# A change to a kernel

A Trainium2 kernel in raw Bass. Each change is traced through the code before it is run; then its result is given, and at the end why.

## The inputs

From the reference program:

~~~python
D_MODEL = 2048
BATCH = 1
SEQ = 256
DEPTH = 1
N_META = 16
BLOCK_Q = 128
ROPE_THETA = 500000.0
EPS = 1e-6
N_DIFF_HEADS = 8
DIFF_HEAD_DIM = 64
DIFF_V_DIM = 2 * DIFF_HEAD_DIM
DIFF_ROT_DIM = DIFF_HEAD_DIM // 4
N_FOX_HEADS = 8
FOX_HEAD_DIM = 128
N_BRANCH = 2
DIFF_QK_W = N_DIFF_HEADS * 2 * DIFF_HEAD_DIM
DIFF_V_W = N_DIFF_HEADS * DIFF_V_DIM
FOX_W = N_FOX_HEADS * FOX_HEAD_DIM
W_IN_SPLITS = (DIFF_QK_W, DIFF_QK_W, DIFF_V_W, FOX_W, FOX_W, FOX_W, N_FOX_HEADS, D_MODEL, D_MODEL)
W_IN_COLS = sum(W_IN_SPLITS)
PEER_HEADS = 8
PEER_N_KEYS = 128
PEER_N_EXPERTS = PEER_N_KEYS * PEER_N_KEYS
PEER_KEY_DIM = 128
PEER_HALF = PEER_KEY_DIM // 2
PEER_TOPK = 16
PEER_CHUNK = 128
kernel_name = 'hybrid_diff_fox_peer_meta'
_drawn_inputs = setup_inputs
def setup_inputs(seed: int = 0) -> dict:
    key = jax.random.key(seed)
    ks = jax.random.split(key, 24)
    f32 = jnp.float32
    nrm = lambda k, shape, sc: jax.random.normal(k, shape, f32) * sc
    L_ = DEPTH
    return {
        'x': nrm(ks[0], (BATCH, SEQ, D_MODEL), 1.0),
        'meta_tokens': nrm(ks[1], (N_META, D_MODEL), 1.0),
        'norm_mix_g': 1.0 + nrm(ks[2], (L_, D_MODEL), 0.02),
        'w_in': nrm(ks[3], (L_, D_MODEL, W_IN_COLS), D_MODEL ** -0.5),
        'b_forget': 2.0 + nrm(ks[4], (L_, N_FOX_HEADS), 0.5),
        'b_gate': nrm(ks[5], (L_, N_BRANCH, D_MODEL), 0.02),
        'diff_q_norm_g': 1.0 + nrm(ks[6], (L_, DIFF_HEAD_DIM), 0.02),
        'diff_k_norm_g': 1.0 + nrm(ks[7], (L_, DIFF_HEAD_DIM), 0.02),
        'fox_q_norm_g': 1.0 + nrm(ks[8], (L_, FOX_HEAD_DIM), 0.02),
        'fox_k_norm_g': 1.0 + nrm(ks[9], (L_, FOX_HEAD_DIM), 0.02),
        'lambda_q1': nrm(ks[10], (L_, DIFF_HEAD_DIM), 0.1),
        'lambda_k1': nrm(ks[11], (L_, DIFF_HEAD_DIM), 0.1),
        'lambda_q2': nrm(ks[12], (L_, DIFF_HEAD_DIM), 0.1),
        'lambda_k2': nrm(ks[13], (L_, DIFF_HEAD_DIM), 0.1),
        'diff_subln_g': 1.0 + nrm(ks[14], (L_, DIFF_V_DIM), 0.02),
        'w_branch_diff': nrm(ks[15], (L_, DIFF_V_W, D_MODEL), DIFF_V_W ** -0.5),
        'w_branch_fox': nrm(ks[16], (L_, FOX_W, D_MODEL), FOX_W ** -0.5),
        'w_out': nrm(ks[17], (L_, D_MODEL, D_MODEL), D_MODEL ** -0.5),
        'norm_peer_g': 1.0 + nrm(ks[18], (L_, D_MODEL), 0.02),
        'peer_w_query': nrm(ks[19], (L_, D_MODEL, PEER_HEADS * PEER_KEY_DIM), D_MODEL ** -0.5),
        'peer_sub_keys': nrm(ks[20], (L_, PEER_HEADS, 2, PEER_N_KEYS, PEER_HALF), PEER_HALF ** -0.5),
        'peer_expert_u': nrm(ks[21], (L_, PEER_N_EXPERTS, D_MODEL), D_MODEL ** -0.5),
        'peer_expert_v': nrm(ks[22], (L_, PEER_N_EXPERTS, D_MODEL), PEER_HEADS ** -0.5),
    }
def setup_inputs(seed=0):
    import zlib
    import numpy as np
    out = dict(_drawn_inputs(seed))
    spreads = {}
    factors = {'b_gate': 5.61,
     'diff_q_norm_g': 3.004,
     'diff_k_norm_g': 3.153,
     'fox_q_norm_g': 17.527,
     'fox_k_norm_g': 18.597,
     'lambda_q1': 6.328,
     'diff_subln_g': 9.302,
     'norm_peer_g': 11.389}
    for name, (base, spread) in spreads.items():
        noise = np.random.default_rng([zlib.crc32(name.encode()), seed]).standard_normal(out[name].shape)
        drawn = base * np.exp(spread * noise) if base else spread * noise
        out[name] = __import__('jax').numpy.asarray(drawn.astype(out[name].dtype))
    for name, factor in factors.items():
        out[name] = (out[name] * factor).astype(out[name].dtype)
    return out
~~~

## The kernel

This version passes the check below. Parts that the changes do not touch are left out, as marked.

~~~python
import numpy as np
from contextlib import ExitStack
import concourse.bass as bass
from concourse import mybir
F32 = mybir.dt.float32
F32R = mybir.dt.float32r
U32 = mybir.dt.uint32
BF16 = mybir.dt.bfloat16
ACT = mybir.ActivationFunctionType
ALU = mybir.AluOpType
AX = mybir.AxisListType
ds = bass.ds
P = 128
D = 2048
KC = D // P
META = 16
T = 256
L = META + T
HEADS = 8
PER_HEAD = 10
# ... lines 21 to 33 left out
B_W_IN = HEADS * PER_HEAD
# ... lines 35 to 37 left out
F_QUERY = F_OUT + B_OUT
F_U = F_QUERY + B_QUERY
F_V = F_U + B_U
# ... lines 41 to 46 stand in the diff
KEYS = (META + P, META + 2 * P)
SC_W = sum(KEYS)
PT_W = 2 * P + META + P + META
WF_LO, WF_W = 32, 32 + HEADS
CONSTS = [("mean2048", P), ("eps", 1), ("rope_cos", T + L), ("rope_sin", T + L), ("mask", SC_W), ("mean64", P),
          ("mean128", P), ("ident", P), ("one", 1),
# ... lines 53 to 57 left out
    at, out = 0, {}
# ... lines 59 to 62 left out
def shape_constants():
    at, width = columns(CONSTS)
    c = np.zeros((P, width), np.float32)
# ... lines 66 to 72 left out
    cc, ss = np.ones((P, L), np.float32), np.zeros((P, L), np.float32)
# ... lines 74 to 93 left out
def spread(ap, dim, n):
    shape = list(ap.shape)
    shape[dim] = n
    return ap.broadcast_to(shape)
class Chain:
    def __init__(self, eng, sem):
        self.eng, self.sem, self.base, self.n = eng, sem, 0, 0
# ... lines 101 to 109 left out
    def enter(self, i, per_turn, first=0):
        self.start = self.base + self.n - first * per_turn
# ... lines 112 to 115 left out
def hybrid_layer(nc, stream, u_cols, u_rows, v_rows, x_t, params, consts, h1_rows, gates_at, cum_at, out):
    with ExitStack() as ctx:
        def sb(name, cols, dt=F32):
# ... lines 119 to 124 stand in the diff
        whi = sb("whi", 4 * HALF, F32R)
        wlo = sb("wlo", 2 * HALF, F32R)
        small = sb("small", 1472)
        psum = ctx.enter_context(nc.psum_tensor("psum", [P, 8 * 512], F32))
        def bank(b, a=0, w=512):
            return psum[:, b * 512 + a:b * 512 + a + w]
        class Region:
            def __init__(self, a, b):
                self.a, self.b, self.first = a, b, a
            def take(self, w):
                a = self.a
                self.a += w
                assert self.a <= self.b, (self.a, self.b)
                return arena[:, a:a + w]
            def again(self):
                return Region(self.first, self.b)
            def sub(self, w):
                a = self.a
                self.take(w)
                return Region(a, a + w)
        MID = NK * T // 2
# ... lines 146 to 151 stand in the diff
        scal = low.take(16)
        r_low = low.sub(MID - low.a)
        r_work = high.sub(NK * T - MID - c_w - P - 2 * HEADS * T)
# ... lines 155 to 157 left out
        C = {n: c_sb[:, a:a + w] for n, (a, w) in c_at.items()}
# ... lines 159 to 161 left out
        gates = r_gates.again().take(2 * KC * T).rearrange("p (g t) -> p g t", g=2 * KC)
        oT = r_o.again().take(2 * HEADS * T).rearrange("p (h j t) -> p h j t", h=HEADS, j=2)
        w0 = r_work.again()
# ... lines 165 to 168 left out
        x_sq = r_gates.again().take(KC * L).rearrange("p (n k t) -> p n k t", n=4, k=KC // 4)
        wf_all = whi[:, HALF:HALF + WF_W * KC].rearrange("p (k c) -> p k c", c=WF_W)
        wf_hi, wf_pad, wf_lo = wf_all[:, :, 0:HEADS], wf_all[:, :, HEADS:WF_LO], wf_all[:, :, WF_LO:WF_W]
# ... lines 172 to 184 stand in the diff
        prob = [w1.take(SC_W) for _ in range(2)] + [small[:, 2 * T + L:2 * T + L + SC_W]]
# ... lines 186 to 193 stand in the diff
        h1T = w2.take(KC * T).rearrange("p (k t) -> p k t", k=KC)
        br = [w2.take(T) for _ in range(2)]
        h2 = merged
        rows = r_o.again().take(2 * D)
        w3 = r_gates.again()
# ... lines 199 to 232 left out
        acc = got[2]
        x_rows = psum[:, 4 * 512:4 * 512 + D]
        x_twice = h1T[:, 0:KC // 2, :].rearrange("p k t -> p (k t)").rearrange("p (k r t) -> p k r t", r=2, t=TS)
# ... lines 236 to 242 stand in the diff
        x_both = xr[:, 0:2 * KC * L].rearrange("p (z k t) -> p k z t", z=2, k=KC)
        y_both = xr[:, 0:2 * KC * T].rearrange("p (z k t) -> p k z t", z=2, k=KC)
        yhi, ylo = (xr[:, n * KC * T:(n + 1) * KC * T].rearrange("p (k t) -> p k t", k=KC) for n in range(2))
# ... lines 246 to 283 left out
        h1_low, h1_high, res, low_rows = arena[:, D:2 * D], arena[:, 2 * D:3 * D], got[0], got[1]
        U_BANKS = (0, 1, 2, 3)
        def score_bank(h, c):
            return bank(2 + c, h % 2 * 2 * NK, 2 * NK)
        def f(ap):
            return ap.bitcast(F32)
        block_landed = [sem(f"block_landed{s}") for s in range(3)]
        landed = [sem(f"half_landed{s}") for s in range(4)]
        hi_done, lo_done, half_done = sem("hi_done"), sem("lo_done"), sem("half_multiplied")
        bank_free = sem("bank_free")
        low_copied, low_added = sem("x_lo_half_copied"), sem("x_lo_half_added")
        loaded, x_loaded = sem("constants_loaded"), [sem(f"x_loaded{n}") for n in range(4)]
        first_loaded, params_loaded, sums_done = sem("first_constants_loaded"), sem("params_loaded"), sem("sums_done")
        wf_split, wf_rest = sem("forget_weights_hi"), sem("forget_weights_lo")
# ... lines 298 to 303 stand in the diff
        forget_abs, cum_done, cum_stored, cum_moved, lam_dots, lam_exp = (
            sem("forget_abs"), sem("cum_done"), sem("cum_stored"), sem("cum_moved"), sem("lambda_dots"),
            sem("lambda_exp"))
        dve_s, act_s = sem("vector_chain"), sem("scalar_chain")
        head_ms, head_std, head_normed = sem("head_mean_square"), sem("head_std"), sem("head_normed")
        rot_done, roped = sem("rope_swapped"), sem("roped")
# ... lines 310 to 332 left out
        o_ms, o_std_done, heads_normed = sem("head_out_mean_square"), sem("head_out_std"), sem("head_out_normed")
# ... lines 334 to 337 left out
        def hi_half(act, base, k):
            s = k % 4
            act.wait_ge(landed[s], base * 4 + 16 * (k // 4 + 1))
            nc.scalar.activation(whi[:, s * HALF:(s + 1) * HALF], raw[:, s * HALF:(s + 1) * HALF],
                                 ACT.Copy).then_inc(hi_done, 1)
        def lo_half(dve, base, k):
            s = k % 4
            dve.wait_ge(hi_done, base + k + 1)
            nc.vector.tensor_tensor(wlo[:, k % 2 * HALF:(k % 2 + 1) * HALF], raw[:, s * HALF:(s + 1) * HALF],
                                    f(whi[:, s * HALF:(s + 1) * HALF]), ALU.subtract).then_inc(lo_done, 1)
        def hi_block(act, b):
            act.wait_ge(block_landed[b % 3], 16 * (b // 3 + (b % 3 == 2)))
            parts = 2 if b == B_U + B_V - 1 else 1
            for z in range(parts):
                at = slice(z * HALF, D if parts == 1 else (z + 1) * HALF)
                nc.scalar.activation(whi[:, b % 2 * D + at.start:b % 2 * D + at.stop], slots[b % 3][:, at],
                                     ACT.Copy).then_inc(hi_done, 2 // parts)
        def lo_block(dve, b):
# ... lines 356 to 359 left out
            if split:
                for z in range(2):
                    if z:
                        dve.wait_ge(hi_done, 2 * F_U + 2 * b + 2)
                    nc.vector.tensor_tensor(lows[b % 2][:, z], *(t[:, z] for t in halves), ALU.subtract).then_inc(lo_done, 1)
            else:
                nc.vector.tensor_tensor(lows[b % 2], *halves, ALU.subtract).then_inc(lo_done, 2)
        @block.sync
        def _(sp):
# ... lines 369 to 385 left out
            sp.dma_start(c_sb[:, FIRST_CONSTS:], consts[:, FIRST_CONSTS:]).then_inc(loaded, 16)
# ... lines 387 to 438 left out
        def _(pe):
            mm = nc.tensor.matmul
# ... lines 441 to 468 left out
            def pair_block(base, k, b_free, b, both, hi, split=None):
                pe.wait_ge(bank_free, b_free)
                first, second = {}, {}
                if split is not None:
                    first, second = ({a - c: split + n + 1 for n, (a, _) in enumerate(PIECES) if c <= a < c + 8}
                                     for c in (0, 8))
                pair_half(base, k, b, both[0:8], hi[0:8], True, False, first)
                pair_half(base, k + 1, b, both[8:16], hi[8:16], False, True, second)
            def mul_block(base, k, b_free, acc, hi, lo, split=None):
                pe.wait_ge(bank_free, b_free)
                first, second = {}, {}
                if split is not None:
                    first, second = ({a - c: split + n + 1 for n, (a, b) in enumerate(PIECES) if c <= a < c + 8}
                                     for c in (0, 8))
                mul_half(base, k, acc, hi[0:8], lo[0:8], True, False, first)
# ... lines 484 to 486 left out
            def factor_and_forget():
                pe.wait_ge(first_loaded, 16)
                pe.wait_ge(sums_done, 1)
                for n in range(4):
                    last = mm(bank(7, 0, L), C["mean2048"], x_sq[:, 0, n, :], start=n == 0, stop=n == 3)
                last.then_inc(ms_done, 1)
                pe.wait_ge(wf_rest, 1)
                for k in range(KC):
                    mm(psum[0:WF_W, 6 * 512:6 * 512 + L], wf_all[:, k, :], xhi[:, k, :], start=k == 0, stop=k == KC - 1,
                       skip_group_check=True)
                    last = mm(psum[0:HEADS, 6 * 512:6 * 512 + L], wf_hi[:, k, :], xlo[:, k, :], start=False, stop=k == KC - 1,
                              skip_group_check=True)
                last.then_inc(forget_ps, 1)
                pe.wait_ge(loaded, 16)
# ... lines 501 to 509 stand in the diff
                    if wide:
                        mul_block(i * 20, 2 * p, i * PER_HEAD + p + 1, bank(p % 2, 0, L), *kv)
                    else:
                        pair_block(i * 20, 2 * p, i * PER_HEAD + p + 1, p % 2, *qg, 0 if first and p == 0 else None)
# ... lines 514 to 527 stand in the diff
                            for c, b in enumerate((3, 6)):
                                r = slice(64 * c, 64 * c + 64)
                                last = mm(bank(b, n * KEYS[0], keys), piece("dq", n * P, P)[r], piece("dk", 0, keys)[r],
                                          start=True, stop=True)
                        last.then_inc(scored, 1)
                    if p == 6:
                        pe.wait_ge(head_normed, i * 2 + 2)
                        for n, keys in enumerate(KEYS):
                            last = mm(bank(4, n * KEYS[0], keys), piece("fq", n * P, P), piece("fk", 0, keys),
                                      start=True, stop=True)
                        last.then_inc(scored, 1)
                    if p in (5, 6):
                        j, b = p - 5, (7, 5)[p - 5]
                        pe.wait_ge(bank_free, i * PER_HEAD + p + 2)
# ... lines 542 to 545 left out
                    if p in (7, 8):
# ... lines 547 to 556 left out
                        last = nc.tensor.transpose(psum[0:META, a:a + P], src[:, KEYS[0] + 2 * P:SC_W], C["ident"])
                        last.then_inc(pt_done, 1)
                    if p in (8, 9):
                        j = p - 8
                        pe.wait_ge(pt_ready, i * 2 + j + 1)
# ... lines 562 to 568 stand in the diff
                        mm(bank(2, j * T + T - META, META), v[j][:, 2 * P:3 * P], pT[j][:, T + META + P:PT_W],
                           start=False, stop=True).then_inc(pv_done, 1)
            head(0, True)
# ... lines 572 to 574 left out
            def branch_block(i, q, split):
                pe.wait_ge(bank_free, i * 2 + (F_BRANCH + q + 1))
# ... lines 577 to 590 left out
            mm(bank(7, 0, T), C["mean2048"], h2_sq[:, 0, :], start=True, stop=False)
            for k in range(SUMMED, KC):
                pe.wait_ge(sq_done, 4 + k + 1)
                last = mm(bank(7, 0, T), C["mean2048"], h2_sq[:, k, :], start=False, stop=k == KC - 1)
            last.then_inc(ms_done, 1)
            def h1_to_rows(b, at, first, end):
                for k in range(first, end):
                    last = nc.tensor.transpose(bank(at, (k - first) * P, P), h1T[:, k, b * P:(b + 1) * P], C["ident"])
                last.then_inc(rows_ps, 1)
            pe.wait_ge(bank_free, 2 + F_QUERY)
# ... lines 601 to 606 left out
            def head_scores(h):
                pe.wait_ge(bank_free, 2 + F_QUERY + h + 1)
# ... lines 609 to 627 left out
            def low(q, c):
                return lows[q % 2][:, c // 8, c % 8 * P:(c % 8 + 1) * P]
            def expert_block(base, b, q):
# ... lines 631 to 633 left out
                else:
                    pe.wait_ge(bank_free, base + b + 1 - (2 if b > 3 else 0))
# ... lines 636 to 651 left out
            def value_block(base, c, first, idle=None, residual=None):
# ... lines 653 to 662 left out
                if first:
                    pe.wait_ge(bank_free, F_V)
                part(0, 0, psum, Whi[q][:, 0:P], False, first, False)
                if first:
                    pe.wait_ge(bank_free, 2 + F_V)
# ... lines 668 to 719 left out
        def _(act):
# ... lines 721 to 723 left out
            act.nop().then_inc(bank_free, 2)
# ... lines 725 to 739 left out
            def token_factor():
                act.wait_ge(params_loaded, 16)
                A(wf_hi, wf, ACT.Copy)
                A(wf_pad.rearrange("p k (r h) -> p k r h", h=HEADS), spread(wf.unsqueeze(2), 2, WF_LO // HEADS - 1),
                  ACT.Copy).then_inc(wf_split, 1)
# ... lines 745 to 747 left out
            def forget_gates():
                A(fg[3][0:HEADS, :], psum[WF_LO:WF_W, 6 * 512:6 * 512 + L], ACT.Copy).then_inc(forget_low, 1)
                act.wait_ge(lam_dots, 1)
                A(scal[:, 4:6], scal[:, 2:4], ACT.Exp).then_inc(lam_exp, 1)
                act.wait_ge(forget_abs, 1)
                ch.link(A(fg[2][0:HEADS, :], fg[1][0:HEADS, :], ACT.Exp))
                A(fg[3][0:HEADS, :], fg[2][0:HEADS, :], ACT.Ln, bias=C["one"][0:HEADS, 0:1]).then_inc(forget_e, 1)
                act.wait_ge(padding_set, 1)
            names = ["dq", "dk", "fq", "fk"]
            def head(i, first):
                for p in range(PER_HEAD):
                    if p == 9:
                        act.wait_ge(half_done, i * 20 + 2 * p + 1)
                        hi_half(act, i * 20, 2 * p + 4)
                        A(sm[:, 18:19], C["eps"], ACT.Sqrt)
                    act.wait_ge(half_done, i * 20 + 2 * p + 2)
                    if p in (0, 2):
                        at, n = QK_AT[names[p]]
                        A(qk_raw[:, at:at + n], bank(p % 2, T, T), ACT.Copy).then_inc(low_copied, 1)
                    elif p > 5:
                        g = i * 4 + (p - 6)
                        A(gates[:, ds(g, 1), :].rearrange("p a t -> p (a t)"), bank(p % 2, T, T), ACT.Copy
                          ).then_inc(low_copied, 1)
                    if p == 9:
                        act.wait_ge(o_ms, i + 1)
                        A(o_std, bank(7, 0, T), ACT.Sqrt, bias=eps).then_inc(o_std_done, 1)
                    if first and p == 0:
                        token_factor()
                    elif not (first and p == 1):
# ... lines 777 to 799 stand in the diff
                        at, n = QK_AT[q]
                        A(qk_std[:, at:at + n], bank(2, 0 if p == 2 else T, T), ACT.Sqrt, bias=eps)
# ... lines 802 to 807 stand in the diff
                        A(v[j][0:META, 2 * P:3 * P], psum[0:META, b * 512 + 2 * P:b * 512 + 3 * P], ACT.Copy)
                        A(v[j][:, 0:2 * P], bank(b, 0, 2 * P), ACT.Copy).then_inc(v_ready, 1)
                        for c in ((0, 1), (2,))[j]:
                            act.wait_ge(masked, i * 3 + c + 1)
                            for n, keys in enumerate(KEYS):
                                s = prob[c][:, n * KEYS[0]:n * KEYS[0] + keys]
                                last = A(s, s, ACT.Exp, scale=-1.0, bias=neg_max[:, 2 * c + n:2 * c + n + 1],
                                         accum_out=zsum[:, 2 * c + n:2 * c + n + 1])
                            last.then_inc(exped, 1)
                    if p in (8, 9):
# ... lines 818 to 824 stand in the diff
            with act.Fori(1, HEADS) as i:
                head(i, False)
            act.wait_ge(o_ready, 2 * HEADS + 1)
            for a, b in PIECES:
                if a == HEADS:
                    act.wait_ge(heads_normed, HEADS)
                A(yhi[:, a:b, :], oT[:, a % HEADS:a % HEADS + b - a, 0 if a >= HEADS else 1, :],
                  ACT.Copy).then_inc(split_hi, 1)
# ... lines 833 to 837 left out
            def branch_low(i, m):
                q, j = m // 2, m % 2
                act.wait_ge(bank_free, i * 2 + (F_BRANCH + q + 2))
                A(br[j], bank(2 * (1 - j) + q, T, T), ACT.Copy).then_inc(low_copied, 1)
            def branch_hi(i, m):
                act.wait_ge(half_done, i * 4 + (2 * F_BRANCH + m + 1))
                branch_low(i, m)
                hi_half(act, i * 4 + 2 * F_BRANCH, m + 4)
# ... lines 846 to 856 left out
            for a, b in PIECES:
# ... lines 858 to 860 left out
                act.wait_ge(bank_free, 2 + F_BRANCH + b)
                A(yhi[:, a:b, :], merged[:, a:b, :], ACT.Copy).then_inc(split_hi, 1)
            hi_half(act, last * 4 + 2 * F_BRANCH, 7)
            A(scal[:, 8:9], C["one"][:, 0:1], ACT.Sqrt)
            with act.Fori(0, B_OUT // 2) as i:
                for q in range(2):
                    for j in range(2):
                        act.wait_ge(half_done, i * 4 + (2 * F_OUT + 2 * q + j + 1))
                        if j:
                            act.wait_ge(bank_free, i * 2 + (F_OUT + q + 3))
# ... lines 871 to 876 left out
            A(rows[:, D + HALF:2 * D], bank(0, 0, HALF), ACT.Copy).then_inc(rows_act, 1)
            for a, b in PIECES:
                act.wait_ge(normed, b)
                A(zhi[:, a:b], h2[:, a:b, :].rearrange("p k (g t) -> p k g t", t=TS), ACT.Copy).then_inc(split_hi, 1)
            act.wait_ge(rows_ps, 3)
            A(rows[:, 0:D], bank(2, 0, D), ACT.Copy)
            A(rows[:, D:D + HALF], bank(6, 0, HALF), ACT.Copy).then_inc(rows_act, 1)
# ... lines 884 to 886 left out
            A(x_twice, spread(h2[:, :, TD:T].unsqueeze(2), 2, 2), ACT.Copy).then_inc(x_doubled, 1)
# ... lines 888 to 896 left out
            def route_scores(t):
                act.wait_ge(scores_sb, t // 2 + 1)
                act.wait_ge(sc_taken, t + 1)
                A(sc, st[:, t // 2, 1 - t % 2, :, :], ACT.Copy).then_inc(sc_ready, 1)
# ... lines 901 to 903 left out
            for q in range(B_QUERY):
                act.wait_ge(half_done, 2 * F_QUERY + 2 * q + 2)
                A(qT[:, q, :], bank(q % 2, T, T), ACT.Copy).then_inc(low_copied, 1)
# ... lines 907 to 921 left out
            def gelu(n):
                act.wait_ge(bank_free, F_U + n + 3)
# ... lines 924 to 930 left out
            def weight_hi(chunk, q):
                act.wait_ge(scaled, chunk + 1)
                A(Whi[q], one_weight(chunk), ACT.Copy)
                A(Wagain[q], one_weight(chunk)[:, P:TD], ACT.Copy).then_inc(w_hi, 1)
            for n in range(B_U):
# ... lines 936 to 942 left out
                A(one_weight(n), bank(U_BANKS[n % 4], TD, TD), ACT.Copy).then_inc(low_part, 1)
# ... lines 944 to 958 left out
            for j in range(2):
                act.wait_ge(low_products, j + 1)
                A(low_rows[0:TS, j * HALF:(j + 1) * HALF], psum[TS:P, 2048 + j * HALF:2048 + (j + 1) * HALF],
                  ACT.Copy).then_inc(low_sb, 1)
            for n in range(4):
                act.wait_ge(last_products, n + 1)
                A(arena[:, n * 512:(n + 1) * 512], bank(n), ACT.Copy).then_inc(out_sb, 1)
# ... lines 966 to 970 left out
        def _(pool):
# ... lines 972 to 975 left out
            nc.gpsimd.memset(padded, 0.0).then_inc(padding_set, 1)
            nc.gpsimd.memset(zeros, 0.0).then_inc(zero_set, 1)
# ... lines 978 to 985 stand in the diff
                               allow_slow_non_contiguous=True).then_inc(cum_moved, 16)
            def mask_head(h):
# ... lines 988 to 994 stand in the diff
                    pool.wait_ge(mask_keys, 2 * h + n + 1)
                    last = nc.gpsimd.tensor_scalar(fox_mask[:, at], fox_mask[:, at],
                                                   cum_queries[:, n * HEADS + h:n * HEADS + h + 1], None, ALU.add)
# ... lines 998 to 1001 left out
            for h in range(HEADS):
                pool.wait_ge(o_ready, 2 * h + 1)
                pool.dma_start(blank[:, h * width:(h + 1) * width].rearrange("p (a n) -> p a n", n=P),
# ... lines 1005 to 1011 stand in the diff
                    pool.wait_ge(bank_free, h * PER_HEAD + p + 3)
                    nc.gpsimd.tensor_tensor(g, g, factor_q, ALU.mult).then_inc(gates_scaled, 1)
            pool.wait_ge(zeroed, 16 * HEADS)
            every = gates_at.rearrange("p c t -> (p c t)").unsqueeze(1)
# ... lines 1016 to 1061 left out
        def _(dve):
# ... lines 1063 to 1078 left out
            def square_sum():
                V.tensor_tensor(x_sq[:, 0], x_sq[:, 0], x_sq[:, 2], ALU.add).then_inc(sums_done, 1)
                dve.wait_ge(wf_split, 1)
                V.tensor_tensor(wf_lo, wf, f(wf_hi), ALU.subtract).then_inc(wf_rest, 1)
# ... lines 1083 to 1097 left out
            def forget_gates():
                z, a_, e_, l_ = (fg[n][0:HEADS, :] for n in range(4))
                dve.wait_ge(forget_low, 1)
                ch.link(V.tensor_tensor(z, psum[0:HEADS, 6 * 512:6 * 512 + L], l_, ALU.add))
                ch.link(V.tensor_tensor(z, z, factor[0:HEADS, :], ALU.mult))
                ch.link(V.tensor_scalar(z, z, C["b_forget"][0:HEADS, :], None, ALU.add))
                ch.link(V.tensor_scalar(a_, z, -1.0, None, ALU.mult))
                V.tensor_tensor(a_, a_, z, ALU.min).then_inc(forget_abs, 1)
                dve.wait_ge(lam_exp, 1)
                ch.link(V.tensor_tensor(scal[:, 6:7], scal[:, 4:5], scal[:, 5:6], ALU.subtract))
                ch.link(V.tensor_scalar(neg_lam, scal[:, 6:7], -1.0, -LAM_INIT, ALU.mult, ALU.add))
                dve.wait_ge(forget_e, 1)
                ch.link(V.tensor_scalar(z, z, 0.0, None, ALU.min))
                ch.link(V.tensor_tensor(z, z, l_, ALU.subtract))
                dve.wait_ge(loaded, 16)
                V.tensor_tensor_scan(e_, C["one"][0:HEADS, :].broadcast_to([HEADS, L]), z, 0.0, ALU.mult,
                                     ALU.add).then_inc(cum_done, 1)
                dve.wait_ge(padding_set, 1)
            def head(i, first):
# ... lines 1117 to 1128 left out
                def evict(p):
                    if p in PAIRS:
                        dve.wait_ge(low_copied, i * len(PAIRS) + (PAIRS.index(p) + 1))
                        if p < 4:
                            at = QK_AT["dq" if p == 0 else "fq"][0]
                            into = qk_raw[:, at:at + T]
                        else:
                            into = gates[:, ds(i * 4 + (p - 6), 1), :].rearrange("p a t -> p (a t)")
                        V.tensor_tensor(into, bank(p % 2, 0, T), into, ALU.add).then_inc(bank_free, 1)
                        if p < 4:
                            dve.wait_ge(bank_free, i * PER_HEAD + p + 3)
                            V.tensor_tensor(into, into, factor_q, ALU.mult).then_inc(low_added, 1)
                    else:
                        at = QK_AT["dk" if p == 1 else "fk"][0]
                        into = qk_raw[:, at:at + L] if p < 4 else vT[p - 4]
                        V.tensor_tensor(into, bank(p % 2, 0, L), factor, ALU.mult).then_inc(bank_free, 1)
                for p in range(PER_HEAD):
                    for j in range(2):
                        dve.wait_ge(half_done, i * 20 + 2 * p + j + 1)
                        if first and (p, j) == (1, 1):
# ... lines 1149 to 1151 left out
                        if first and p < 2:
# ... lines 1153 to 1157 left out
                                token_factor()
                                evict(0)
                            if (p, j) == (1, 1):
# ... lines 1161 to 1166 stand in the diff
                        if (p, j) == (3, 1):
                            normed_piece("dq")
                            normed_piece("dk").then_inc(head_normed, 1)
                        if (p, j) == (4, 1):
                            dve.wait_ge(head_normed, i * 2 + 1)
                            ch.link(V.tensor_tensor(rope_b, qk[:, 0:T + L], C["rope_cos"], ALU.mult))
                            dve.wait_ge(rot_done, i + 1)
                            ch.link(V.tensor_tensor(rope_a, rope_a, C["rope_sin"], ALU.mult))
                            V.tensor_tensor(qk[:, 0:T + L], rope_b, rope_a, ALU.add).then_inc(roped, 1)
                        if (p, j) == (5, 0):
                            dve.wait_ge(head_std, i * 2 + 2)
                            ch.link(V.reciprocal(qk_std[:, T + L:QK_W], qk_std[:, T + L:QK_W]))
                        if (p, j) == (5, 1):
                            normed_piece("fq")
                            normed_piece("fk").then_inc(head_normed, 1)
                            dve.wait_ge(scored, 1)
                            dve.wait_ge(scored, i * 2 + 1)
                            mask_max(0, 3, C["mask"])
                        if (p, j) == (6, 0):
                            mask_max(1, 6, C["mask"])
                        if (p, j) == (6, 1):
# ... lines 1188 to 1190 left out
                            mask_max(2, 4, fox_mask)
# ... lines 1192 to 1231 left out
            def piece_lo(src, n, count):
                a, b = PIECES[n]
                dve.wait_ge(split_hi, count + n + 1)
                V.tensor_tensor(ylo[:, a:b, :], src, f(yhi[:, a:b, :]), ALU.subtract).then_inc(split_lo, 1)
# ... lines 1236 to 1238 left out
            def merge_product(i, q, j):
                dve.wait_ge(half_done, i * 4 + (2 * F_BRANCH + 2 * q + j + 1))
                if j == 0:
                    lo_half(dve, i * 4 + 2 * F_BRANCH, 2 * q + 2)
                    dve.wait_ge(sig_done, i * 2 + q + 1)
                    dve.wait_ge(bank_free, i * 2 + (F_BRANCH + q + 2))
# ... lines 1245 to 1248 left out
            def merge_sum(i, q):
                V.tensor_tensor(merged[:, ds(i * 2 + q, 1), :].rearrange("p a t -> p (a t)"), br[0], br[1],
                                ALU.add).then_inc(bank_free, 1)
# ... lines 1252 to 1265 left out
            for n, (a, b) in enumerate(PIECES):
                if a == HEADS:
                    merge_product(last, 1, 1)
                    merge_sum(last, 1)
                    dve.wait_ge(bank_free, 2 + F_OUT)
                piece_lo(merged[:, a:b, :], n, 10)
            lo_half(dve, last * 4 + 2 * F_BRANCH, 5)
            for k in range(KC):
# ... lines 1274 to 1278 left out
                V.tensor_tensor(h1T[:, k, :], bank(q, 0, T), h1T[:, k, :], ALU.add).then_inc(bank_free, 1)
                lo_half(dve, 2 * F_OUT, 2 * k + 3)
                dve.wait_ge(bank_free, F_OUT + k + 3)
# ... lines 1282 to 1289 left out
            def h2_lo(n):
                a, b = PIECES[n]
                dve.wait_ge(split_hi, 15 + n + 1)
                V.tensor_tensor(zlo[:, a:b], h2[:, a:b, :].rearrange("p k (g t) -> p k g t", t=TS), f(zhi[:, a:b]),
                                ALU.subtract).then_inc(split_lo, 1)
            dve.wait_ge(bank_free, 2 + F_QUERY)
# ... lines 1296 to 1384 left out
            for k in range(2 * B_QUERY):
                dve.wait_ge(half_done, 2 * F_QUERY + k + 1)
                lo_half(dve, 2 * F_QUERY, k + 2)
                if k % 2:
                    q = k // 2
                    dve.wait_ge(low_copied, HEADS * len(PAIRS) + 2 * B_BRANCH + q + 1)
                    V.tensor_tensor(qT[:, q, :], bank(q % 2, 0, T), qT[:, q, :], ALU.add).then_inc(bank_free, 1)
# ... lines 1392 to 1399 left out
            def weight_lo(chunk):
                q = chunk % 2
                dve.wait_ge(w_hi, chunk + 1)
                V.tensor_tensor(Wlo[q], W[:, chunk, :], f(Whi[q]), ALU.subtract).then_inc(w_lo, 1)
            def expert_sum(n):
                dve.wait_ge(half_done, 2 * F_U + 2 * n + 2)
                dve.wait_ge(low_part, n + 1)
                V.tensor_tensor(W[:, n, :], bank(U_BANKS[n % 4], 0, TD), W[:, n, :], ALU.add).then_inc(bank_free, 1)
# ... lines 1408 to 1448 left out
def lay_out(inputs):
# ... lines 1450 to 1452 left out
    dq, dk, dv, fq, fk, fv, wf, ga, gb = (w_in[:, a:b] for a, b in zip(cuts[:-1], cuts[1:]))
# ... lines 1454 to 1456 left out
    dq, dk = (w.reshape(D, HEADS, P)[:, :, turned].reshape(D, n) for w in (dq, dk))
# ... lines 1458 to 1463 left out
    first = cols.reshape(KC, P, F_U, P).transpose(2, 1, 0, 3).reshape(F_U, P, D)
# ... lines 1465 to 1468 left out
    for at, part in ((0, first), (F_U, u[0:2])):
# ... lines 1470 to 1473 left out
    at, width = columns(PARAMS)
# ... lines 1475 to 1492 left out
def kernel(**inputs):
# ... lines 1494 to 1501 left out
    cum_at = nc.dram_tensor("cum_logf", (HEADS, L), F32, kind="Internal").ap()
# ... lines 1503 to 1506 left out
~~~

## The check

Each version is built for the chip and then run in the instruction-level simulator with its race detector on. The run must end, and the outputs must be finite and agree with the reference within bounds. A version can fail by a data race, a semaphore race, a deadlock, NaN or inf, wrong values, a read of memory that it has not written, or a refusal by the build. The simulator fills memory that was never written with NaN and refuses most reads of bytes that still belong to an earlier tile. The race detector takes semaphore waits and drains, with what follows from them, as order. Queue order serves between TensorE's matmuls and transposes, except in the row-tile case below; on another engine it does not order a compute instruction's write after an earlier compute instruction's read, whatever the distance. It also counts as data races, when nothing orders them, two engines on one PSUM bank and 32-partition quadrant, reads included; two matmuls from different row tiles of one tiling mode into one bank and quadrant; and two Pool instructions in which different Q7 cores both read or both write the same 16 partitions, the cores being counted from each operand's start partition. A wait on an engine's compute instruction covers its earlier compute instructions. Most reads of SBUF or PSUM bytes last written under another tensor's name are refused, padding included.

## Change 1, to the kernel above

~~~diff
--- before.py
+++ after.py
@@ -41,6 +41,8 @@
 BLOCKS = F_V + B_V
 PIECES = [(0, 2), (2, 4), (4, 8), (8, 12), (12, 16)]
 STARTS = {a: n for n, (a, b) in enumerate(PIECES)}
+KEYS_AT_WORK = 5
+SQUARES = 2 * (T + L) + 2 * P
 QK_AT = {"dq": (0, T), "dk": (T, L), "fq": (T + L, T), "fk": (2 * T + L, L)}
 QK_W = 2 * (T + L)
 PAIRS = (0, 2, 6, 7, 8, 9)
@@ -119,6 +121,8 @@
             return ctx.enter_context(nc.sbuf_tensor(name, [P, cols], dt))
         def sem(name):
             return ctx.enter_context(nc.semaphore(name))
+        with nc.sbuf_tensor("squares", [P, SQUARES], F32R) as squares:
+            pass
         arena = sb("arena", NK * T)
         xr = sb("xr", 2 * KC * L, F32R)
         raw = sb("raw", 4 * HALF)
@@ -146,6 +150,7 @@
         low, high = Region(0, MID), Region(MID, NK * T)
         c_at, c_w = columns(CONSTS)
         p_at, p_w = columns(PARAMS)
+        low.take(SQUARES)
         xT = low.take(KC * L).rearrange("p (k t) -> p k t", k=KC)
         r_gates = low.sub(2 * KC * T)
         p_sb = low.take(p_w)
@@ -172,13 +177,14 @@
         factor, factor_q = rstd0[:, 0:L], rstd0[:, META:L]
         w1 = r_work.again()
         qk_raw = w1.take(QK_W)
-        qk_sq = w1.take(QK_W)
+        sq_hi, sq_lo = (squares[:, n * (T + L):(n + 1) * (T + L)] for n in range(2))
+        exact = {m: squares[:, SQUARES - (n + 1) * P:SQUARES - n * P] for n, m in enumerate(("mean64", "mean128"))}
         qk_std = w1.take(QK_W)
         qk = w1.take(QK_W)
+        rope_a, rope_b, fox_mask = w1.take(T + L), qk_raw[:, 0:T + L], w1.take(SC_W)
         assert w1.a <= r_work.a + KC * L
         w1.a = w0.a
-        rope_a, rope_b = w1.take(T + L), qk_sq[:, 0:T + L]
-        cum_keys = r_low.again().take(HEADS * L)
+        cum_low = r_low.again()
         o_sq, o_std = small[:, T + L:2 * T + L], small[:, 2 * T + L + SC_W:3 * T + L + SC_W]
         padded = w1.sub(768 + 2 * PT_W)
         vT = [w1.take(L), small[:, T:T + L]]
@@ -186,8 +192,10 @@
         v = [padded.take(384) for _ in range(2)]
         pT = [padded.take(PT_W) for _ in range(2)]
         padded = padded.again().take(768 + 2 * PT_W)
-        fox_mask, cum_queries = w1.take(SC_W), w1.take(2 * HEADS)
+        cum_queries = w1.take(2 * HEADS)
         sm = w1.take(24)
+        cum_at_work = w1.take(KEYS_AT_WORK * L)
+        cum_keys = [cum_at_work[:, h * L:(h + 1) * L] if h < KEYS_AT_WORK else cum_low.take(L) for h in range(HEADS)]
         neg_max, zsum, zinv = sm[:, 0:6], sm[:, 6:12], sm[:, 12:18]
         w2 = r_work.again()
         merged = w2.take(KC * T).rearrange("p (k t) -> p k t", k=KC)
@@ -236,7 +244,7 @@
         slots = [raw[:, 0:D], raw[:, D:2 * D], top.take(D)]
         gate_in = [small[:, 2 * n * TD:2 * (n + 1) * TD] for n in range(2)]
         zeros = r_low.again()
-        zeros.take(HEADS * L)
+        zeros.take((HEADS - KEYS_AT_WORK) * L)
         zeros = zeros.take(P)
         W = arena[:, 0:NK * TD].rearrange("p (c t) -> p c t", c=NK)
         xhi, xlo = (xr[:, n * KC * L:(n + 1) * KC * L].rearrange("p (k t) -> p k t", k=KC) for n in range(2))
@@ -298,6 +306,7 @@
         sq_done, ms_done, std_done = sem("squares_done"), sem("mean_square_done"), sem("std_done")
         g_loaded, squared, gates_scaled, forget_low = (
             sem("norm_weights_loaded"), sem("head_squares"), sem("gates_scaled"), sem("forget_low_rows"))
+        squares_low, means_exact, o_squared = sem("squares_low"), sem("means_exact"), sem("head_out_squares")
         h2_weighted, h1_summed = sem("h2_weighted"), sem("h1_squares_summed")
         normed, split_hi, split_lo = sem("normed"), sem("x_hi_done"), sem("x_lo_done")
         forget_ps, forget_z, forget_e = sem("forget_logits"), sem("forget_z"), sem("forget_ln")
@@ -501,9 +510,9 @@
             def piece(name, a=0, w=None):
                 at, n = QK_AT[name]
                 return qk[:, at + a:at + (n if w is None else a + w)]
-            def sq(name):
-                at, n = QK_AT[name]
-                return qk_sq[:, at:at + n]
+            def mean(into, name, a, n):
+                mm(into, exact[name], sq_hi[:, a:a + n], start=True, stop=False)
+                return mm(into, exact[name], sq_lo[:, a:a + n], start=False, stop=True)
             def head(i, first):
                 for p in range(PER_HEAD):
                     wide = p in (1, 3, 4, 5)
@@ -514,14 +523,16 @@
                     if first and p == 1:
                         factor_and_forget()
                     if p == 2:
-                        pe.wait_ge(squared, i * 4 + 2)
+                        pe.wait_ge(squares_low, i * 3 + 1)
                         pe.wait_ge(o_ready, i * 2 + 1)
-                        mm(bank(2, 0, T), C["mean64"], sq("dq"), start=True, stop=True)
-                        mm(bank(3, 0, L), C["mean64"], sq("dk"), start=True, stop=True).then_inc(head_ms, 1)
+                        if first:
+                            pe.wait_ge(means_exact, 1)
+                        mean(bank(2, 0, T), "mean64", 0, T)
+                        mean(bank(3, 0, L), "mean64", T, L).then_inc(head_ms, 1)
                     if p == 4:
-                        pe.wait_ge(squared, i * 4 + 4)
-                        mm(bank(2, T, T), C["mean128"], sq("fq"), start=True, stop=True)
-                        mm(bank(4, 0, L), C["mean128"], sq("fk"), start=True, stop=True).then_inc(head_ms, 1)
+                        pe.wait_ge(squares_low, i * 3 + 2)
+                        mean(bank(2, T, T), "mean128", 0, T)
+                        mean(bank(4, 0, L), "mean128", T, L).then_inc(head_ms, 1)
                     if p == 5:
                         pe.wait_ge(roped, i + 1)
                         for n, keys in enumerate(KEYS):
@@ -562,7 +573,8 @@
                         pe.wait_ge(o_ready, i * 2 + j + 1)
                         pe.wait_ge(v_ready, i * 2 + j + 1)
                         if j:
-                            mm(bank(7, 0, T), C["mean128"], o_sq, start=True, stop=True).then_inc(o_ms, 1)
+                            pe.wait_ge(squares_low, i * 3 + 3)
+                            mean(bank(7, 0, T), "mean128", 0, T).then_inc(o_ms, 1)
                         mm(bank(2, j * T, T), v[j][:, 0:P], pT[j][:, 0:T], start=True, stop=False)
                         mm(bank(2, j * T + P - META, META + P), v[j][:, P:2 * P], pT[j][:, T:T + META + P],
                            start=False, stop=False)
@@ -777,23 +789,6 @@
                         for j in range(2):
                             if (p, j) != (9, 0):
                                 hi_half(act, i * 20, 2 * p + 4 + j)
-                    if p < 4:
-                        if p % 2:
-                            act.wait_ge(bank_free, i * PER_HEAD + p + 3)
-                        else:
-                            act.wait_ge(low_added, i * 2 + (p // 2 + 1))
-                        at, n = QK_AT[names[p]]
-                        A(qk_sq[:, at:at + n], qk_raw[:, at:at + n], ACT.Square).then_inc(squared, 1)
-                    if first and p == 1:
-                        act.wait_ge(forget_ps, 1)
-                        for k in range(5, 8):
-                            hi_half(act, 0, k)
-                        forget_gates()
-                    if p == 4:
-                        act.wait_ge(head_normed, i * 2 + 1)
-                        for a, b in ((0, 32), (32, 0), (64, 96), (96, 64)):
-                            last = A(rope_a[a:a + 32, :], qk[b:b + 32, 0:T + L], ACT.Copy)
-                        last.then_inc(rot_done, 1)
                     if p in (2, 4):
                         q, k = (("dq", "dk"), ("fq", "fk"))[p // 2 - 1]
                         act.wait_ge(head_ms, i * 2 + p // 2)
@@ -802,6 +797,28 @@
                         at, n = QK_AT[k]
                         A(qk_std[:, at:at + n], bank(3 if p == 2 else 4, 0, L), ACT.Sqrt,
                           bias=eps).then_inc(head_std, 1)
+                    if p < 4:
+                        if p % 2:
+                            act.wait_ge(bank_free, i * PER_HEAD + p + 3)
+                        else:
+                            act.wait_ge(low_added, i * 2 + (p // 2 + 1))
+                        at, n = QK_AT[names[p]]
+                        A(sq_hi[:, p % 2 * T:p % 2 * T + n], qk_raw[:, at:at + n], ACT.Square)
+                        A(qk_std[:, at:at + n], qk_raw[:, at:at + n], ACT.Square).then_inc(squared, 1)
+                    if first and p == 1:
+                        act.wait_ge(forget_ps, 1)
+                        for k in range(5, 8):
+                            hi_half(act, 0, k)
+                        forget_gates()
+                        act.wait_ge(loaded, 16)
+                        for n, name in enumerate(exact):
+                            last = A(exact[name], C[name], ACT.Copy)
+                        last.then_inc(means_exact, 1)
+                    if p == 4:
+                        act.wait_ge(head_normed, i * 2 + 1)
+                        for a, b in ((0, 32), (32, 0), (64, 96), (96, 64)):
+                            last = A(rope_a[a:a + 32, :], qk[b:b + 32, 0:T + L], ACT.Copy)
+                        last.then_inc(rot_done, 1)
                     if p in (5, 6):
                         j, b = p - 5, (7, 5)[p - 5]
                         act.wait_ge(vt_done, i * 2 + j + 1)
@@ -818,7 +835,8 @@
                         j = p - 8
                         act.wait_ge(pv_done, i * 2 + j + 1)
                         if j == 0:
-                            A(o_sq, bank(2, 0, T), ACT.Square)
+                            A(sq_hi[:, 0:T], bank(2, 0, T), ACT.Square)
+                            A(o_sq, bank(2, 0, T), ACT.Square).then_inc(o_squared, 1)
                         A(oT[:, ds(i, 1), j, :].rearrange("p a t -> p (a t)"), bank(2, j * T, T),
                           ACT.Copy).then_inc(o_ready, 1)
             head(0, True)
@@ -978,8 +996,9 @@
             pool.wait_ge(cum_done, 1)
             pool.dma_start(cum_at, fg[2][0:HEADS, :]).then_inc(cum_stored, 16)
             pool.wait_ge(cum_stored, 16)
-            pool.dma_start(cum_keys, cum_at.rearrange("h t -> (h t)").unsqueeze(0).broadcast_to([P, HEADS * L])
-                           ).then_inc(cum_moved, 16)
+            for a, b, into in ((0, KEYS_AT_WORK, cum_at_work), (KEYS_AT_WORK, HEADS, r_low.again().take((HEADS - KEYS_AT_WORK) * L))):
+                pool.dma_start(into, cum_at[a:b, :].rearrange("h t -> (h t)").unsqueeze(0).broadcast_to([P, (b - a) * L])
+                               ).then_inc(cum_moved, 16)
             for n in range(2):
                 pool.dma_start(cum_queries[:, n * HEADS:(n + 1) * HEADS],
                                cum_at[:, META + n * P:META + (n + 1) * P].rearrange("h q -> q h"),
@@ -988,7 +1007,7 @@
                 pool.wait_ge(masked, 3 * h)
                 for n, keys in enumerate(KEYS):
                     at = slice(n * KEYS[0], n * KEYS[0] + keys)
-                    nc.gpsimd.tensor_tensor(fox_mask[:, at], C["mask"][:, at], cum_keys[:, h * L:h * L + keys],
+                    nc.gpsimd.tensor_tensor(fox_mask[:, at], C["mask"][:, at], cum_keys[h][:, 0:keys],
                                             ALU.subtract).then_inc(mask_keys, 1)
                 for n, keys in enumerate(KEYS):
                     at = slice(n * KEYS[0], n * KEYS[0] + keys)
@@ -1005,7 +1024,7 @@
                                spread(zeros.unsqueeze(1), 1, width // P)).then_inc(zeroed, 16)
                 if h == 0:
                     pool.wait_ge(loaded, 16)
-                    pool.wait_ge(cum_moved, 48)
+                    pool.wait_ge(cum_moved, 64)
                 mask_head(h)
                 for p in range(6, PER_HEAD):
                     g = gates[:, h * 4 + p - 6, :]
@@ -1161,6 +1180,13 @@
                                 forget_gates()
                         elif j:
                             evict(p)
+                        if (p, j) in ((2, 0), (4, 0)):
+                            a = (p - 2) // 2 * (T + L)
+                            dve.wait_ge(squared, i * 4 + p)
+                            V.tensor_tensor(sq_lo, qk_std[:, a:a + T + L], f(sq_hi), ALU.subtract).then_inc(squares_low, 1)
+                        if (p, j) == (9, 0):
+                            dve.wait_ge(o_squared, i + 1)
+                            V.tensor_tensor(sq_lo[:, 0:T], o_sq, f(sq_hi[:, 0:T]), ALU.subtract).then_inc(squares_low, 1)
                         if (p, j) == (3, 0):
                             dve.wait_ge(head_std, i * 2 + 1)
                             ch.link(V.reciprocal(qk_std[:, 0:T + L], qk_std[:, 0:T + L]))
~~~

### Trace

1. Hunks, in order.
- Constants: `KEYS_AT_WORK = 5`, `SQUARES = 2*528 + 256 = 1312`.
- An SBUF tensor `squares` (F32R) is opened and closed before `arena`, so it shares arena's first columns; `low.take(SQUARES)` sets aside 1312 columns there.
- `qk_sq` becomes `sq_hi`, `sq_lo` and `exact` inside `squares`; `rope_a` and `fox_mask` move, `rope_b` aliases `qk_raw[:, 0:528]`.
- `cum_keys` splits: heads 0-4 in the work region, 5-7 in `r_low`; `zeros` moves.
- New semaphores `squares_low`, `means_exact`, `o_squared`.
- PE: head means become two F32R matmuls into banks 2, 3, 4, 7.
- ACT: Sqrt moves ahead of Square; Square is written twice; `exact` is filled; the p=4 rotation comes after Sqrt.
- Pool: two cum DMAs, threshold 64. DVE: three `sq_lo` subtractions a head.

2. Space. The printed tensors come to 131072 (arena) + 34816 + 16384 + 16384 + 8192 + 5888 = 212736 bytes per partition, just under about 208 KiB. A live `squares` of 5248 bytes would not fit, but its `with` ends before `sb("arena", ...)`, so arena takes the same base. The columns set aside at the start of `low` match.

3. Regions. MID is 16384. Low holds 1312 + 4352 + 8192 + p_w + 16, leaving 2512 - p_w for `r_low`. It now needs 816 + 128 = 944, so p_w may reach 1568; the old layout needed p_w ≤ 1520. In work, `qk_raw`, `qk_std`, `qk`, `rope_a`, `fox_mask` make 3168 + 528 + 416 = 4112, below the asserted 4352. After `w0.a` come 1600 + 272 + 832 + 40 + 1360 = 4104 against 3688 before. `c_w` and w0's takes are partly left out, so this total cannot be formed.

4. Names. Does any read of `squares` meet bytes last written as arena? ACT writes `sq_hi` and `exact`, DVE writes `sq_lo`, all under `squares`; PE and `f(sq_hi)` read that tensor. `W` and the final output copies write arena before reading it, long after the heads. Lines 246-283, with other late views, are left out.

5. `exact`: slices 1184:1312 and 1056:1184 are disjoint from `sq_lo` at 528:1056. ACT fills both after `act.wait_ge(loaded, 16)`; PE has `pe.wait_ge(means_exact, 1)` before the first mean. 1/64 and 1/128 are powers of two, so rounding loses nothing.

6. Counts. ACT raises `squared` four times a head, DVE waits `i*4 + p`: 2 and 4 for i=0, 14 and 16 for i=3, 30 and 32 for i=7. `squares_low` rises three times a head; PE waits 1, 2, 3, then 22, 23, 24 for i=7. `o_squared` is i+1. `cum_moved` gets four DMAs of 16, matching 64.

7. Does the wait at DVE (2,0) close a cycle? It needs ACT's Square at p=1, which needs `bank_free` i*10+4 from evict(1), earlier on DVE. In head 0 that Square also precedes `forget_ps` on ACT, as before. PE issues p=2's matmuls before waiting for `squares_low`. Weights for the block after next come from `hi_half`, which in ACT p=2 precedes the `head_ms` wait. No cycle.

8. (4,0) and p=4. DVE needs the fk Square from ACT p=3, which needs evict(3) at (3,1), earlier. ACT p=4 then waits `head_ms` i*2+2 before the rotation; DVE (4,1) waits `rot_done`. PE gives that mean before its `roped` wait at p=5, so the reordered Sqrt cannot block it.

9. (9,0). `o_squared` needs ACT p=8, hence `pv_done` from PE p=8, hence `pt_ready` i*2+1. `half_done` i*20+19, already awaited at (9,0), comes from PE after it passed that `pt_ready` wait. PE's p=9 mean waits only after its pair block. ACT p=9's `o_ms` wait follows. This closes.

10. Reuse of `sq_hi`. At p=2 ACT overwrites 0:256 with fq; the earlier readers are DVE (2,0) and PE's mean. The order is `squares_low` to PE, `head_ms` to ACT, and Sqrt with its `head_ms` wait now stands before this Square. That explains the move. At p=8 ACT is past `head_ms` i*2+2; at the next head's p=0 it is past `o_ms`.

11. Reuse of `sq_lo`. DVE rewrites it at (4,0) after `squared` i*4+4, given by ACT after `head_ms` i*2+1, so PE has read it. (9,0) and the next (2,0) follow through `o_squared` and through `squared` after `o_ms`.

12. `qk_std` now holds raw squares first. Sqrt overwrites dq/dk at p=2 after `head_ms`, which follows DVE's subtraction; fq/fk likewise at p=4. The next head's Square comes after the DVE normed reads through `head_normed`, PE and `pv_done`. In head 0 the early Square lands at columns 1056:2112, where `qk_sq` stood.

13. `rope_b` over `qk_raw`: DVE's normed_piece reads dq and dk, then DVE writes the same bytes. Queue order is not enough, but `dve.wait_ge(head_normed, i * 2 + 1)` covers both reads; ACT's Squares were awaited at (2,0). The next head's writers of dq and dk wait `half_done` from PE, which passed `roped` at p=5.

14. PSUM. Bank 2's right half is written at p=4 while ACT read its left half for Sqrt at p=2: `squares_low` i*3+2 follows ACT p=3, which is later. The Trainium skill says `first_mm` clears bits over the whole bank, not data; each two-matmul mean is finished before another start. Bank 2 at p=9 waits `o_ready` i*2+2, after ACT's reads.

15. `fox_mask` now lies over w0's first 4352 columns. Pool writes after `cum_moved` 64, after `cum_done`; who reads those columns is left out. `cum_at_work` is last read at h=4, before the branch phase.

16. Legality and value. The subtraction F32 minus bitcast F32 into F32R is the form of `lo_half`; all operands start at partition 0. hi + lo keeps nearly full precision of each square. Pool gets no PSUM operand.

17. Weighing. No printed fault was found. The riskiest access is ACT's rewrite of `sq_hi` at p=2, closed by `act.wait_ge(head_ms, i * 2 + p // 2)`. What remains open is the work-region total and unseen arena views; the forecast is a pass.

Verdict before the run: it passes the check (chance of passing: 77 in 100).

### Result

The version passed the check. It also gave the right result on a Trainium2 chip.

## Why change 1 passed

A near version read memory that it had not written, or went out of bounds:

~~~text
RuntimeError: Attempt to read data for sbuf tensor arena (id: 7) accessed memory that's potentially conflicting with
  - squares (line 122, 
~~~

From that version to this one (the hunks that bear on the fault; 7 others are left out):

~~~diff
--- before.py
+++ after.py
@@ -42,4 +42,6 @@
 PIECES = [(0, 2), (2, 4), (4, 8), (8, 12), (12, 16)]
 STARTS = {a: n for n, (a, b) in enumerate(PIECES)}
+KEYS_AT_WORK = 5
+SQUARES = 2 * (T + L) + 2 * P
 QK_AT = {"dq": (0, T), "dk": (T, L), "fq": (T + L, T), "fk": (2 * T + L, L)}
 QK_W = 2 * (T + L)
@@ -120,5 +122,5 @@
         def sem(name):
             return ctx.enter_context(nc.semaphore(name))
-        with nc.sbuf_tensor("squares", [P, 2 * (T + L) + 2 * P], F32R) as squares:
+        with nc.sbuf_tensor("squares", [P, SQUARES], F32R) as squares:
             pass
         arena = sb("arena", NK * T)
@@ -149,4 +151,5 @@
         c_at, c_w = columns(CONSTS)
         p_at, p_w = columns(PARAMS)
+        low.take(SQUARES)
         xT = low.take(KC * L).rearrange("p (k t) -> p k t", k=KC)
         r_gates = low.sub(2 * KC * T)
~~~

The rule comes from the check and the near version's message: most reads, under one tensor's name, of bytes last written under another's are refused.

`with nc.sbuf_tensor("squares", [P, SQUARES], F32R)` closes before `arena = sb("arena", NK * T)`, so `arena` starts on the same bytes. `squares` covers `2 * 528 + 256 = 1312` columns, 5248 bytes per partition.

In this version `low.take(SQUARES)` comes before `xT = low.take(KC * L)`. `xT` thus starts at arena column 1312, and nothing printed in the low region shares columns 0 to 1311 during the head loop.

The near version declared the same 1312 columns but had no `low.take(SQUARES)`. There `xT` held columns 0 to 4351, so ACT's and DVE's writes to `sq_hi`, `sq_lo` and `exact` fell inside `xT`. A read of `arena` was then refused as conflicting with `squares`. The message does not show which read it was; `xT` is the likely view. Its values would also have been overwritten (likely, not run on the chip).

Later, `W` and the final `A(arena[:, n * 512:(n + 1) * 512], bank(n), ACT.Copy)` write those columns again under `arena`.

The trace in hindsight. Steps 2 and 4 decided it: the shared base, "The columns set aside at the start of `low` match", and every use of `squares` written under its own name. The last step instead named the `sq_hi` rewrite as riskiest; its `head_ms` wait does hold.



Recounted: 212736 bytes, just under about 212,800; bounds 1568 and 1520 on `p_w`; 4104 against 3688; `squares_low` 22, 23, 24 for i=7.

Steps 3, 4 and 15 rested on left-out lines (`c_w`, w0's takes, lines 246 to 283, readers under `fox_mask`). The pass settles the space total and shows that the check met no such conflict.

To carry over. When a tensor is closed early so that a later one shares its bytes, check that the later tensor's own layout sets aside exactly those columns for as long as the first name is in use, and that it writes them under its own name before reading them again.
